# Transformer trunk: RMSNorm, retention, pooling mixer, grouped top-2 experts, final norm

A Trainium2 kernel in raw Bass, and a series of changes to it. Each change is traced through the code, then its result is given.

The kernel runs a sequence of phases over 16 tiles of 128 tokens: a norm with transpose, retention, an output projection, routing with expert layers, a pooling mixer and a final norm. Each phase opens a `Scope` with its own on-chip tensors and semaphores, and gives each engine that it uses its own instruction stream. Sync and gpsimd issue the DMAs, tensor does matmuls and transposes, scalar does activations and high-part splits, vector does elementwise work, and gpsimd computes the inverse roots. Helpers such as `skewed`, `pairs` and `staggered` put the work of neighbouring tiles into one loop step, with many buffers reused through two or four slots. Inside a phase, counting semaphores order the engines: a consumer of tile data waits for a count derived from its tile index, and a producer waits, directly or through a chain of other waits, for the reader of the slot that it overwrites.

## The inputs

The reference program's inputs, by name, type and shape:

~~~text
x: float32 [1, 2048, 1024]
norm_mix: float32 [2, 1024]
norm_ffn: float32 [2, 1024]
ret_w_in: float32 [1, 1024, 6144]
ret_w_out: float32 [1, 2048, 1024]
pool_w: float32 [1, 4, 256, 256]
pool_scale: float32 [1, 1024]
moe_w_group: float32 [2, 1024, 4]
moe_b_group: float32 [2, 4]
moe_w_expert: float32 [2, 1024, 32]
moe_b_expert: float32 [2, 4, 8]
moe_w_gate: float32 [2, 32, 1024, 256]
moe_w_up: float32 [2, 32, 1024, 256]
moe_w_down: float32 [2, 32, 256, 1024]
final_norm: float32 [1024]
~~~

## The kernel

This version passes the check below. Parts that the changes do not touch are left out, as marked.

~~~python
from contextlib import ExitStack
import numpy as np
import concourse.bass as bass
from concourse import mybir
F32 = mybir.dt.float32
F32R = mybir.dt.float32r
I32 = mybir.dt.int32
ALU = mybir.AluOpType
ACT = mybir.ActivationFunctionType
AX = mybir.AxisListType
P = 128
SEQ = 2048
D = 1024
DC = D // P
TILES = SEQ // P
EPS = 1e-6
HEADS = 4
DK = D // HEADS
DV = 2 * DK
VDIM = HEADS * DV
VC = VDIM // P
CHUNK = 64
ROPE_BASE = 10000.0
WINDOWS = (2, 4, 8, 16)
REACH = max(WINDOWS)
PG = len(WINDOWS)
PGD = D // PG
GROUPS = 4
PER_GROUP = 8
EXPERTS = GROUPS * PER_GROUP
TOPK = 2
FF = 256
FC = FF // P
ROUTES = GROUPS + EXPERTS
BLOCKS = SEQ * TOPK // P + EXPERTS
BIG = 1e30
def ds(start, size):
    return bass.ds(start, size)
def three_pass(pe, out, x_hi, x_lo, w_hi, w_lo, first, last):
    pe.matmul(out, x_hi, w_hi, start=first, stop=False)
    pe.matmul(out, x_hi, w_lo, start=False, stop=False)
    return pe.matmul(out, x_lo, w_hi, start=False, stop=last)
def skewed(eng, n, front, back, unroll):
    def step(t, slot, more=True):
        if more:
            front(t + 1, (slot + 1) % unroll)
        back(t, slot)
    front(0, 0)
    with eng.Fori(0, n // unroll - 1) as i:
        for slot in range(unroll):
            step(unroll * i + slot, slot)
    for slot in range(unroll):
        step(n - unroll + slot, slot, slot < unroll - 1)
def pairs(eng, n, step):
    with eng.Fori(0, n // 2) as i:
        step(2 * i, 0)
        step(2 * i + 1, 1)
class Scope:
    def __init__(self, nc, tag, past):
        self.nc, self.tag, self.ctx, self.ticks = nc, tag, ExitStack(), {}
        self.sems, self.past = [], past
    def __enter__(self):
        self.ctx.__enter__()
        return self
    def __exit__(self, *a):
        self.ctx.__exit__(*a)
        if self.past:
            for sem in self.past[-1].sems:
                self.nc.release_semaphore(sem)
        self.past.append(self)
    def clear_before(self, eng):
        for sem in self.past[-1].sems:
            eng.sem_clear(sem)
    def sb(self, name, shape, dt=F32):
        return self.ctx.enter_context(self.nc.sbuf_tensor(f"{self.tag}_{name}", shape, dt))
    def slots(self, name, n, shape, dt=F32):
        t = self.sb(name, [shape[0], n] + shape[1:], dt)
        return [t[:, i] for i in range(n)]
    def ps(self, name, shape, dt=F32):
        return self.ctx.enter_context(self.nc.psum_tensor(f"{self.tag}_{name}", shape, dt))
    def sem(self, name):
        self.sems.append(self.nc.alloc_semaphore(f"{self.tag}_{name}"))
        return self.sems[-1]
    def passed(self, eng):
        eng.sem_inc(self.ticks[eng.engine], 1)
    def block(self):
# ... lines 87 to 89 left out
def moe_phase(nc, past, tag, h, w_gate, w_up, w_down, y_rows, token_of_row, block_of_expert, ident):
    with Scope(nc, tag, past) as s:
# ... lines 92 to 136 left out
        CHUNKS = 6
        HI_ORDER = (4, 0, 5, 1, 2, 3)
# ... lines 139 to 148 left out
        HI, LO = (gu_hi, dn_hi), (gu_lo, dn_lo)
# ... lines 150 to 167 left out
        def _(sp):
            def load(e, par, wait):
                if wait:
                    sp.wait_ge(gu_split, 4 * (e - 1))
                sp.dma_start(raw_gate[par][:, :, :], w_gate[e].rearrange("(c p) f -> p c f", p=P)
                             ).then_inc(gate_landed[par], 16)
                sp.dma_start(raw_up[par][:, :, :], w_up[e].rearrange("(c p) f -> p c f", p=P)
                             ).then_inc(up_landed[par], 16)
                if wait:
                    sp.wait_ge(dn_split, 2 * (e - 1))
                sp.dma_start(raw_down[par][:, :, :], w_down[e].rearrange("(c p) d -> p c d", p=P)
                             ).then_inc(down_landed[par], 16)
            load(0, 0, False)
            load(1, 1, False)
            with sp.Fori(1, EXPERTS // 2) as i:
                load(2 * i, 0, True)
                load(2 * i + 1, 1, True)
# ... lines 185 to 188 left out
            def gather(b):
                if not (isinstance(b, int) and b == 0):
                    pool.wait_ge(xT_ready, 2 * b)
                pool.tensor_copy(row_index[:, :], token_of_row[:, ds(b, 1)]).then_inc(index_ready, 1)
                pool.wait_ge(index_ready, 1)
                pool.wait_ge(index_ready, b + 1)
                pool.indirect_dma_start(
                    out=rows[:, :], out_offset=None, in_=h[:, :],
                    in_offset=bass.IndirectOffsetOnAxis(ap=row_index[:, 0:1], axis=0),
                ).then_inc(rows_landed, 16)
# ... lines 199 to 203 left out
            def step(b, fill=lambda: None):
                gather(b + 2)
                fill()
                pool.wait_ge(y_left, b + 1)
                pool.wait_ge(y_right, b + 1)
                pool.wait_ge(y_stored, 16 * b)
                pool.sem_inc(y_free, 1)
                pool.dma_start(y_rows[ds(b * P, P), :], y[:, ds(b % 2, 1), :].rearrange("p a d -> p (a d)")
                               ).then_inc(y_stored, 16)
# ... lines 213 to 224 left out
            def split_w(e, pair, par, k):
                act.wait_ge(landed[k][par], 16 * (pair + 1))
                act.activation(chunk(HI, par, k), chunk(None, par, k), ACT.Copy).then_inc(w_hi_ready, 1)
            def split_x(b, j):
                act.wait_ge(xT_ready, 2 * b + j + 1)
                c = slice(4 * j, 4 * j + 4)
                act.activation(x_hi[:, c, :], ps_x[:, c, :], ACT.Copy).then_inc(x_hi_ready, 1)
# ... lines 232 to 264 left out
        def _(dve):
            def split_w(e, par, k):
                dve.wait_ge(w_hi_ready, CHUNKS * e + HI_ORDER.index(k) + 1)
                dve.tensor_tensor(chunk(LO, par, k), chunk(None, par, k),
                                  chunk(HI, par, k).bitcast(F32), ALU.subtract).then_inc(gu_split, 1)
            def split_x(b, j):
                c = slice(4 * j, 4 * j + 4)
                dve.wait_ge(x_hi_ready, 2 * b + j + 1)
                dve.tensor_tensor(x_lo[:, c, :], ps_x[:, c, :], x_hi[:, c, :].bitcast(F32),
                                  ALU.subtract).then_inc(x_split, 1)
            def block(b, fill):
                for j in range(FC):
# ... lines 277 to 279 left out
                for j in range(FC):
                    dve.wait_ge(hT_hi_ready, 2 * b + j + 1)
                    dve.tensor_tensor(hT_lo[:, j, :], ps_hT[j][:, 0:P], hT_hi[:, j, :].bitcast(F32),
                                      ALU.subtract).then_inc(hT_split, 1)
                    split_x(b + 1, j)
                for k in range(2, 4):
# ... lines 286 to 302 left out
        def _(pe):
# ... lines 304 to 309 left out
            def block(e, par, b):
# ... lines 311 to 318 left out
                for j in range(FC):
                    pe.wait_ge(hid_ready, 2 * b + j + 1)
                    pe.transpose(ps_hT[j][:, 0:P], hid[:, j, :], ident[:, :]).then_inc(hT_ready, 1)
                    if j == 0:
                        transpose_rows(b + 1)
# ... lines 324 to 333 left out
                            last.then_inc(y_summed, 1)
            def expert(e, par, more):
                over_blocks(pe, e, lambda b: block(e, par, b), lambda b: block(e, par, b),
                            ready=(gu_split, 4 * (e + 1)))
            transpose_rows(0)
            over_experts(pe, expert)
def norm_transpose_phase(nc, past, x, gain, hT, ident, ident_table):
    with Scope(nc, "norm0", past) as s:
        gain_b = s.sb("gain_b", [P, D])
        x_in = s.slots("x_in", 4, [P, D])
        square = s.sb("square", [P, D])
        sumsq = s.slots("sumsq", 2, [P, 1])
        mean_eps = s.slots("mean_eps", 2, [P, 1])
        power = s.sb("power", [P, 1])
        rstd = s.slots("rstd", 2, [P, 1])
        hn = s.slots("hn", 2, [P, D])
        ps_t = [s.ps(f"ps_t{i}", [P, DC, P]) for i in range(2)]
        ident_landed = s.sem("ident_landed")
        gain_landed = s.sem("gain_landed")
        x_landed = [s.sem(f"x_landed{i}") for i in range(4)]
        power_set = s.sem("power_set")
        sumsq_ready = s.sem("sumsq_ready")
        mean_ready = s.sem("mean_ready")
        rstd_ready = s.sem("rstd_ready")
        hn_ready = s.sem("hn_ready")
# ... lines 359 to 362 left out
        H = DC // 2
        @blk.sync
        def _(sp):
            def load(t, slot):
                if not isinstance(t, int):
                    sp.wait_ge(hn_ready, t - 3)
                sp.dma_start(x_in[slot][:, :], x[ds(t * P, P), :]).then_inc(x_landed[slot], 16)
            for t in range(4):
                load(t, t)
                if t == 0:
                    sp.dma_start(gain_b[:, :], gain.rearrange("(a d) -> a d", a=1).to_broadcast([P, D])
                                 ).then_inc(gain_landed, 16)
                    sp.dma_start(ident[:, :], ident_table).then_inc(ident_landed, 16)
            with sp.Fori(1, TILES // 4) as i:
                for slot in range(4):
                    load(4 * i + slot, slot)
        @blk.gpsimd
        def _(pool):
            pool.memset(power[:, :], -0.5).then_inc(power_set, 1)
            pool.wait_ge(power_set, 1)
            def step(t, par):
                pool.wait_ge(sumsq_ready, t + 1)
                s.passed(pool)
                pool.tensor_scalar(mean_eps[par][:, :], sumsq[par][:, :], 1.0 / D, EPS,
                                   ALU.mult, ALU.add).then_inc(mean_ready, 1)
                pool.wait_ge(mean_ready, t + 1)
                pool.tensor_tensor(rstd[par][:, :], mean_eps[par][:, :], power[:, :],
                                   ALU.pow).then_inc(rstd_ready, 1)
            pairs(pool, TILES, step)
        @blk.scalar
        def _(act):
            def front(t, slot):
                par = slot % 2
                act.wait_ge(x_landed[slot], 4 * (t - slot) + 16)
                act.wait_ge(sumsq_ready, t)
                if not isinstance(t, int) or t >= 2:
                    act.wait_ge(rstd_ready, t - 1)
                act.activation(square[:, :], x_in[slot][:, :], ACT.Square,
                               accum_out=sumsq[par][:, :]).then_inc(sumsq_ready, 1)
            def back(t, slot):
                par = slot % 2
                act.wait_ge(transposed, t + 1)
                s.passed(act)
                act.activation(hT[:, 0:H, ds(t * P, P)], ps_t[par][:, 0:H, :], ACT.Copy).then_inc(left_copied, 1)
            skewed(act, TILES, front, back, 4)
        @blk.vector
        def _(dve):
            dve.wait_ge(gain_landed, 16)
            def front(t, slot):
                par = slot % 2
                dve.wait_ge(rstd_ready, t + 1)
                if not isinstance(t, int) or t >= 2:
                    dve.wait_ge(transposed, t - 1)
                dve.scalar_tensor_tensor(out=hn[par][:, :], in0=x_in[slot][:, :], scalar=rstd[par][:, 0:1],
                                         in1=gain_b[:, :], op0=ALU.mult, op1=ALU.mult).then_inc(hn_ready, 1)
            def back(t, slot):
                par = slot % 2
                dve.wait_ge(transposed, t + 1)
                dve.tensor_copy(hT[:, H:DC, ds(t * P, P)], ps_t[par][:, H:DC, :]).then_inc(right_copied, 1)
            skewed(dve, TILES, front, back, 4)
        @blk.tensor
        def _(pe):
            def step(t, par):
                pe.wait_ge(hn_ready, t + 1)
                if not isinstance(t, int) or t >= 2:
                    pe.wait_ge(left_copied, t - 1)
                    pe.wait_ge(right_copied, t - 1)
                for c in range(DC):
                    last = pe.transpose(ps_t[par][:, c, :], hn[par][:, c * P:(c + 1) * P], ident[:, :])
                last.then_inc(transposed, 1)
            pe.wait_ge(ident_landed, 16)
            step(0, 0)
            step(1, 1)
            with pe.Fori(1, TILES // 2) as i:
                step(2 * i, 0)
                step(2 * i + 1, 1)
def retention_phase(nc, past, hT, w_in, rope, decay, mask, qk_rows, gate_rows, y_rows, ident, expert_rows):
    with Scope(nc, "ret", past) as s:
        raw = s.sb("raw", [P, DC, 512])
        w_hi = s.slots("w_hi", 2, [P, DC, 512], F32R)
        w_lo = s.slots("w_lo", 2, [P, DC, 512], F32R)
        x_hi = s.slots("x_hi", 2, [P, DC, P], F32R)
        x_lo = s.slots("x_lo", 2, [P, DC, P], F32R)
        gate = s.slots("gate", 2, [P, DV])
        rope_in = s.slots("rope_in", 2, [P, 3, P])
# ... lines 448 to 504 left out
        T = TILES
        FIRST_SPARE = SEQ * TOPK
        ZR = (BLOCKS * P - FIRST_SPARE) // (HEADS * T)
        QK, GATE, VALUE = KINDS = range(3)
        HB = (T // 2) // 2
        def passes(eng, body):
            with eng.Fori(0, HEADS // 2) as hp:
                for hh in range(2):
                    for kind in KINDS:
                        after = 2 * hp + 1 if hh == 0 else 2 - 2 * hp
                        body(kind, 2 * hp + hh, 6 * hp + 3 * hh + kind, (3 * hh + kind) % 2, after)
        def over_tiles(eng, tile, half):
            with eng.Fori(0, HB) as i:
                tile(2 * i, 0, i, True)
# ... lines 519 to 527 left out
        def _(sp):
            sp.dma_start(decay_sb[:, :], decay).then_inc(consts_landed, 16)
            sp.dma_start(mask_sb[:, :, :], mask).then_inc(consts_landed, 16)
            def load_half(kind, h, j):
                rows = w_in[j * (D // 2):(j + 1) * (D // 2), :].rearrange("(c p) n -> p c n", p=P)
                c = slice(4 * j, 4 * j + 4)
                if kind == QK:
                    sp.dma_start(raw[:, c, 0:DK], rows[:, :, ds(h * DK, DK)]).then_inc(raw_landed[j], 16)
                    sp.dma_start(raw[:, c, DK:2 * DK], rows[:, :, ds(D + h * DK, DK)]).then_inc(raw_landed[j], 16)
                else:
                    base = 2 * D + (VDIM if kind == GATE else 0)
                    sp.dma_start(raw[:, c, :], rows[:, :, ds(base + h * DV, DV)]).then_inc(raw_landed[j], 32)
            def load_rope(t, par, used):
                if used is not None:
                    sp.wait_ge(rope_parts, used)
                sp.dma_start(rope_in[par][:, :, :], rope[ds(t * P, P), :].rearrange("p (a d) -> p a d", a=3)
                             ).then_inc(rope_landed[par], 16)
            load_half(QK, 0, 0)
            load_half(QK, 0, 1)
            sp.wait_ge(zeros_set, 1)
            for j in range(2):
                sp.wait_ge(w_split, 8 * (j + 1))
                load_half(GATE, 0, j)
            load_rope(0, 0, None)
            load_rope(1, 1, None)
            def one_pass(kind, h, p, slot, after):
                def half(j):
                    sp.wait_ge(w_split, T * (p + 1) + 8 * (j + 1))
                    s.passed(sp)
                    load_half((kind + 2) % 3, h if kind == QK else after, j)
                    s.passed(sp)
                def load_qk(t, par):
                    g = h * T + t
                    sp.dma_start(qk_in[par][:, :, :].rearrange("p a d -> p (a d)"),
                                 qk_rows[ds(g * P, P), :]).then_inc(qk_landed[par], 16)
                def load_gate(t, par):
                    g = h * T + t
                    sp.dma_start(gate[par][:, :], gate_rows[ds(g * P, P), :]).then_inc(gate_landed[par], 16)
                def tile(t, par, i, more):
                    g, G = h * T + t, p * T + t
                    if kind == GATE:
                        sp.wait_ge(consumed, G + 2)
                        sp.dma_start(gate_rows[ds(g * P, P), :], gate[par][:, :]).then_inc(gate_stored[par], 16)
                    elif kind == QK:
                        sp.wait_ge(roped, g + 1)
# ... lines 573 to 575 left out
                    else:
                        sp.wait_ge(y_ready, g + 1)
                        sp.dma_start(y_rows[ds(t * P, P), ds(h * DV, DV)], y_out[par][:, :]).then_inc(y_stored[par], 16)
                        sp.dma_start(expert_rows[ds(FIRST_SPARE + g * ZR, ZR), :].rearrange("r (a n) -> (r a) n", a=2),
                                     zeros[0:2 * ZR, :]).then_inc(zeros_stored, 16)
# ... lines 581 to 595 left out
                    load_gate(1, 1)
                over_tiles(sp, tile, half)
            passes(sp, one_pass)
            for i in range(2):
                sp.wait_ge(y_stored[i], 8 * T * HEADS)
                sp.wait_ge(rope_landed[i], 8 * T * HEADS + 16)
                sp.wait_ge(raw_landed[i], 32 * (3 * HEADS + 2))
            sp.wait_ge(zeros_stored, 16 * T * HEADS)
        @blk.gpsimd
        def _(pool):
            s.clear_before(pool)
            pool.memset(zeros[:, :], 0.0).then_inc(zeros_set, 1)
            pool.memset(power[:, :], -0.5).then_inc(power_set, 1)
            pool.wait_ge(power_set, 1)
            with pool.Fori(0, HEADS * T) as g:
                pool.wait_ge(mean_ready, g + 1)
                s.passed(pool)
                pool.tensor_scalar(var_eps[:, :], mean_var[:, 1:2], 1.0, EPS, ALU.mult, ALU.add).then_inc(var_ready, 1)
                pool.wait_ge(var_ready, g + 1)
                pool.tensor_tensor(rstd[:, :], var_eps[:, :], power[:, :], ALU.pow).then_inc(rstd_ready, 1)
        def w_chunk(buf, i, par):
            return buf[:, ds(i, 1), par * 256:(par + 1) * 256]
        @blk.scalar
        def _(act):
            act.wait_ge(power_set, 1)
            act.activation(warm[:, :], power[:, :], ACT.Silu).then_inc(consumed, 1)
            act.wait_ge(consts_landed, 32)
            def split_w(slot, i, par):
                act.activation(w_chunk(w_hi[slot], i, par), w_chunk(raw, i, par), ACT.Copy).then_inc(w_hi_ready, 1)
            def split_x(t, par):
                act.activation(x_hi[par][:, :, :], hT[:, :, ds(t * P, P)], ACT.Copy).then_inc(x_hi_ready, 1)
            for j in range(2):
                act.wait_ge(raw_landed[j], 32)
                with act.Fori(4 * j, 4 * j + 4) as i:
                    split_w(0, i, 0)
                    split_w(0, i, 1)
            split_x(0, 0)
            def one_pass(kind, h, p, slot, after):
                def tile(t, par, i, more):
                    g, G = h * T + t, p * T + t
                    act.wait_ge(projected, G)
                    s.passed(act)
                    split_x(0 if isinstance(t, int) and t == T - 1 else t + 1, 1 - par)
                    split_w(1 - slot, i, par)
                    if kind == VALUE:
                        act.wait_ge(qk_transposed, g + 1)
                        act.wait_ge(mixed, g)
                        act.activation(qkT[:, :, :], ps_t[:, :, :], ACT.Copy).then_inc(qkT_ready, 1)
                    act.wait_ge(projected, G + 1)
                    if kind == GATE:
                        act.wait_ge(gate_stored[par], 8 * (g - par))
                        act.activation(gate[par][:, :], ps_p[par][:, :], ACT.Silu).then_inc(consumed, 1)
                    elif kind == QK:
# ... lines 649 to 652 left out
                        act.activation(qk_dec[:, 1, :, :].rearrange("p b d -> p (b d)"), ps_p[par][:, DK:2 * DK],
                                       ACT.Copy, scale=decay_sb[:, ds(3 * h + 1, 1)]).then_inc(consumed, 1)
                    else:
                        act.wait_ge(outer_ready, g)
                        act.activation(value[:, :], ps_p[par][:, :], ACT.Copy).then_inc(consumed, 1)
                def half(j):
                    if j == 0:
                        act.wait_ge(raw_landed[1], 32 * (p + 2))
                if kind == GATE:
                    act.wait_ge(y_ready, T * h)
                act.wait_ge(raw_landed[0], 32 * (p + 2))
                over_tiles(act, tile, half)
            passes(act, one_pass)
        @blk.vector
        def _(dve):
            dve.wait_ge(consts_landed, 32)
            def split_w(slot, i, par):
                dve.tensor_tensor(w_chunk(w_lo[slot], i, par), w_chunk(raw, i, par),
                                  w_chunk(w_hi[slot], i, par).bitcast(F32), ALU.subtract).then_inc(w_split, 1)
            def split_x(t, par):
                dve.tensor_tensor(x_lo[par][:, :, :], hT[:, :, ds(t * P, P)], x_hi[par][:, :, :].bitcast(F32),
                                  ALU.subtract).then_inc(x_split, 1)
            with dve.Fori(0, DC) as i:
                dve.wait_ge(w_hi_ready, 2 * i + 1)
                split_w(0, i, 0)
                dve.wait_ge(w_hi_ready, 2 * i + 2)
                split_w(0, i, 1)
            dve.wait_ge(x_hi_ready, 1)
            split_x(0, 0)
            def rope_tile(h, t, par, G):
                g = h * T + t
                dve.wait_ge(roped, g)
                dve.wait_ge(consumed, G + 2)
                dve.wait_ge(rope_landed[par], 8 * (g - par) + 16)
                dve.wait_ge(qk_stored[par], 8 * (g - par))
                rp, out = rope_in[par], qk_out[par]
# ... lines 689 to 697 left out
            def retain_tile(h, t, par):
# ... lines 699 to 709 left out
                dve.scalar_tensor_tensor(out=state[:, :, :], in0=state[:, :, :], scalar=decay_sb[:, ds(3 * h + 2, 1)],
                                         in1=ps_state[:, :, :], op0=ALU.mult, op1=ALU.add).then_inc(state_ready, 1)
                dve.wait_ge(rstd_ready, g + 1)
                dve.tensor_scalar(normed[:, :], ps_o[:, :], mean_var[:, 0:1], rstd[:, 0:1],
                                  ALU.subtract, ALU.mult).then_inc(normed_ready, 1)
                dve.wait_ge(normed_ready, g + 1)
                dve.wait_ge(gate_landed[par], 8 * (g - par) + 16)
                dve.wait_ge(y_stored[par], 8 * (g - par))
                dve.tensor_tensor(y_out[par][:, :], normed[:, :], gate[par][:, :], ALU.mult).then_inc(y_ready, 1)
            def one_pass(kind, h, p, slot, after):
# ... lines 720 to 723 left out
                def tile(t, par, i, more):
                    G = p * T + t
                    dve.wait_ge(x_hi_ready, G + 2)
                    split_x(0 if isinstance(t, int) and t == T - 1 else t + 1, 1 - par)
                    dve.wait_ge(w_hi_ready, G + T + 1)
                    split_w(1 - slot, i, par)
                    if kind == QK:
# ... lines 731 to 736 left out
        def _(pe):
            def one_pass(kind, h, p, slot, after):
                def tile(t, par, i, more):
# ... lines 740 to 768 left out
                    last.then_inc(outer_ready, 1)
                pe.wait_ge(w_split, T * (p + 1))
                s.passed(pe)
                over_tiles(pe, tile, lambda j: None)
# ... lines 773 to 814 left out
    def wait_consts(self, eng):
        eng.wait_ge(self.consts, 80)
# ... lines 817 to 869 left out
def staggered(eng, step, stages):
    def which(i):
        return [0 <= i - k < TILES for k in range(stages)]
    lead = stages - 1
    n = (TILES - lead - 2) // 2
    for i in range(lead):
        step(i, i % 2, which(i))
    with eng.Fori(0, n) as j:
        step(2 * j + lead, lead % 2, [True] * stages)
        step(2 * j + lead + 1, (lead + 1) % 2, [True] * stages)
    for i in range(lead + 2 * n, TILES + stages - 1):
        step(i, i % 2, which(i))
def output_projection_phase(nc, past, x, y_rows, w_out, gain, router, bias, x_rows, h_rows, logits, ident):
    with Scope(nc, "outp", past) as s:
# ... lines 884 to 905 left out
        NG = VC // 4
# ... lines 907 to 918 left out
            def step(i, par, has):
                if has[0] and not (isinstance(i, int) and i == 0):
                    sp.wait_ge(y_transposed, NG * i)
                    load_y(i, 1)
                if has[1]:
                    t = i - 1
                    if not (isinstance(t, int) and t == 0):
                        sp.wait_ge(tail.xn_ready, t)
                    sp.dma_start(x_in[:, :], x[ds(t * P, P), :]).then_inc(x_landed, 16)
                if has[2]:
                    tail.store_h(sp, i - 2)
                if has[0] and not (isinstance(i, int) and i >= TILES - 1):
                    sp.wait_ge(y_transposed, NG * i + 2)
                    load_y(i + 1, 0)
                if has[1]:
                    tail.store_x(sp, t, 1 - par)
# ... lines 935 to 937 left out
        def _(pool):
            s.clear_before(pool)
            pool.memset(power[:, :], -0.5).then_inc(power_set, 1)
            pool.wait_ge(power_set, 1)
            with pool.Fori(0, TILES) as t:
                tail.invert(pool, t, power[:, :])
        @blk.scalar
        def _(act):
            def w_parts():
                for c in range(VC):
                    act.wait_ge(w_landed[c % len(raw)], 16 * (c // len(raw) + 1))
                    act.activation(w_hi[:, c, :], raw[c % len(raw)], ACT.Copy).then_inc(w_hi_ready, 1)
            def step(i, par, has):
                for k in range(NG):
                    if has[0]:
                        if k == 0 and not (isinstance(i, int) and i == 0):
                            act.wait_ge(out_ready, i - 1)
                        act.wait_ge(y_transposed, NG * i + k + 1)
                        act.activation(yT_hi[par][:, 4 * k:4 * k + 4, :], ps_yt[k % 2][:, :, :], ACT.Copy
                                       ).then_inc(y_hi_ready, 1)
                    if has[2] and k in (1, 2):
                        tail.copy_half(act, i - 2, k - 1)
                if has[1]:
                    tail.square(act, i - 1, 1 - par)
                if isinstance(i, int) and i == 0:
                    w_parts()
            staggered(act, step, 4)
# ... lines 965 to 973 left out
            def step(i, par, has):
                for k in range(NG):
                    if has[0]:
                        dve.wait_ge(y_hi_ready, NG * i + k + 1)
                        c = slice(4 * k, 4 * k + 4)
                        dve.tensor_tensor(yT_lo[par][:, c, :], ps_yt[k % 2][:, :, :], yT_hi[par][:, c, :].bitcast(F32),
                                          ALU.subtract).then_inc(y_split, 1)
                    if has[2] and k == 0:
                        tail.norm(dve, i - 2, par)
                    if has[3] and k == 0:
                        tail.keep_logits(dve, i - 3)
                if has[1]:
                    t = i - 1
                    dve.wait_ge(out_ready, t + 1)
                    dve.wait_ge(x_landed, 16 * (t + 1))
                    tail.xn_free(dve, t, 1 - par)
                    dve.tensor_tensor(tail.xn[1 - par][:, :], ps_out[1 - par][:, :], x_in[:, :], ALU.add
                                      ).then_inc(tail.xn_ready, 1)
                if isinstance(i, int) and i == 0:
                    w_parts()
# ... lines 994 to 1027 left out
def dispatch_phase(nc, past, tag, logits, consts, weight, row_of_token, token_of_row, block_of_expert):
    T = TILES
# ... lines 1030 to 1077 left out
        def _(sp):
            for dst, src in ((c_upper[:, :], consts["upper"]), (c_ones[:, :], consts["ones"]),
                             (c_iota[:, :], consts["iota"]), (c_token[:, :], consts["token"]),
                             (c_step[:, 0, :], consts["step"]), (c_rank[:, 0, :], consts["rank"])):
                sp.dma_start(dst, src).then_inc(consts_landed, 16)
        @blk.gpsimd
        def _(pool):
            s.clear_before(pool)
        @blk.scalar
        def _(act):
            act.wait_ge(shifted, 1)
            act.activation(e4[:, :, :], d4[:, :, :], ACT.Exp).then_inc(exps_ready, 1)
            act.wait_ge(gap_ready, 1)
            act.activation(ratio[:, :, :], ratio[:, :, :], ACT.Exp).then_inc(ratio_ready, 1)
# ... lines 1092 to 1198 left out
class Combine:
    def __init__(self, s, x_rows, y_rows, weight, row_of_token, gain):
# ... lines 1201 to 1219 left out
        self.rstd2_ready = s.sem("rstd2_ready")
    def load_gain(self, sp):
        sp.dma_start(self.gain2_b[:, :], self.gain.rearrange("(a d) -> a d", a=1).to_broadcast([P, D])
                     ).then_inc(self.gain_landed, 16)
    def load(self, sp, t, par):
        if not (isinstance(t, int) and t < 2):
            sp.wait_ge(self.half_ready, t - 1)
        sp.dma_start(self.x_res[par][:, :], self.x_rows[ds(t * P, P), :]).then_inc(self.x2_landed[par], 16)
    def gather(self, pool, t, par):
        if not (isinstance(t, int) and t == 0):
            pool.wait_ge(self.picked_landed[1 - par], 16 * (t + par))
            if not (isinstance(t, int) and t < 2):
                pool.wait_ge(self.x2_ready, t - 1)
            self.s.passed(pool)
        pool.tensor_copy(self.index[:, :], self.row_of_token[:, :, ds(t, 1)].rearrange("p k a -> p (k a)")
                         ).then_inc(self.index_ready, 1)
        pool.wait_ge(self.index_ready, 1)
        pool.sem_clear(self.index_ready)
        for k in range(TOPK):
            pool.indirect_dma_start(
                out=self.picked[par][k][:, :], out_offset=None, in_=self.y_rows[:, :],
                in_offset=bass.IndirectOffsetOnAxis(ap=self.index[:, k:k + 1], axis=0),
            ).then_inc(self.picked_landed[par], 16)
    def add(self, dve, t, par):
        dve.wait_ge(self.x2_landed[par], 8 * (t - par) + 16)
        dve.wait_ge(self.picked_landed[par], 16 * (t - par) + 32)
        for k in range(TOPK):
            if k:
# ... lines 1248 to 1253 left out
    def square(self, act, t, par):
# ... lines 1255 to 1257 left out
        act.activation(self.squares[:, :], self.x2[par][:, :], ACT.Square, accum_out=self.sumsq2[:, :]
                       ).then_inc(self.sumsq2_ready, 1)
    def invert(self, pool, t, power, used):
        pool.wait_ge(self.sumsq2_ready, t + 1)
        if not (isinstance(t, int) and t == 0):
# ... lines 1263 to 1266 left out
        pool.wait_ge(self.mean2_ready, t + 1)
        pool.tensor_tensor(self.rstd2[:, :], self.mean_eps2[:, :], power, ALU.pow).then_inc(self.rstd2_ready, 1)
    def norm(self, dve, t, par, out, done):
        dve.wait_ge(self.rstd2_ready, t + 1)
        dve.scalar_tensor_tensor(out=out, in0=self.x2[par][:, :], scalar=self.rstd2[:, 0:1],
                                 in1=self.gain2_b[:, :], op0=ALU.mult, op1=ALU.mult).then_inc(done, 1)
def pool_phase(nc, past, x_in_rows, y_rows, weight, row_of_token, gain_mix, windows, w_pool, scale,
               gain, router, bias, x_rows, h_rows, logits, ident):
    with Scope(nc, "pool", past) as s:
# ... lines 1276 to 1290 left out
        pooled_copied = s.sem("pooled_copied")
        mixed = s.sem("mixed")
        scaled_ready = s.sem("scaled_ready")
        blk = s.block()
        @blk.sync
        def _(sp):
            comb.load(sp, 0, 0)
            comb.load_gain(sp)
            sp.wait_ge(comb.picked_landed[0], 32)
            sp.dma_start(band[:, :, :], windows).then_inc(consts_landed, 16)
            sp.dma_start(w_sb[:, :, :], w_pool.rearrange("g (c p) n -> p (g c) n", p=P)).then_inc(consts_landed, 16)
            sp.dma_start(scale_b[:, :], scale.rearrange("(a d) -> a d", a=1).to_broadcast([P, D])
                         ).then_inc(consts_landed, 16)
            tail.load_consts(sp)
            def step(i, par, has):
                if has[0] and not (isinstance(i, int) and i >= TILES - 1):
                    comb.load(sp, i + 1, 1 - par)
                if has[2]:
                    tail.store_h(sp, i - 2)
                if has[1]:
                    tail.store_x(sp, i - 1, 1 - par)
            staggered(sp, step, 4)
            tail.drain_stores(sp)
        @blk.gpsimd
        def _(pool):
            s.clear_before(pool)
            pool.memset(power[:, :], -0.5).then_inc(power_set, 1)
            pool.wait_ge(power_set, 1)
            comb.gather(pool, 0, 0)
            comb.gather(pool, 1, 1)
            def step(i, par, has):
                if has[0]:
                    comb.invert(pool, i, power[:, :], hp_ready)
                    if not (isinstance(i, int) and i >= TILES - 2):
                        comb.gather(pool, i + 2, par)
                if has[1]:
                    tail.invert(pool, i - 1, power[:, :])
            staggered(pool, step, 4)
        @blk.scalar
        def _(act):
            def step(i, par, has):
                if has[0]:
                    comb.square(act, i, par)
                if has[1]:
                    act.wait_ge(pooled, i)
                    if not (isinstance(i, int) and i == 1):
                        act.wait_ge(mixed, i - 1)
                    act.activation(pooledT[:, :, :], ps_pt[:, :, :], ACT.Copy).then_inc(pooled_copied, 1)
                if has[2]:
                    tail.copy_half(act, i - 2, 0)
                    tail.copy_half(act, i - 2, 1)
                if has[1]:
                    tail.square(act, i - 1, 1 - par)
            staggered(act, step, 4)
        @blk.vector
        def _(dve):
            dve.wait_ge(comb.gain_landed, 16)
            def step(i, par, has):
                if isinstance(i, int) and i == 1:
                    dve.wait_ge(consts_landed, 48)
                    tail.wait_consts(dve)
                if has[0]:
                    if not (isinstance(i, int) and i < 2):
                        dve.wait_ge(tail.xn_ready, i - 1)
                        dve.wait_ge(hp_ready, i - 1)
                    comb.add(dve, i, par)
                if has[2]:
                    tail.norm(dve, i - 2, par)
                if has[0]:
                    if not (isinstance(i, int) and i < 2):
                        dve.wait_ge(pooled, i)
                    comb.norm(dve, i, par, hp[par][:, :], hp_ready)
                if has[3]:
                    tail.keep_logits(dve, i - 3)
                if has[1]:
                    t, q = i - 1, 1 - par
                    dve.wait_ge(mixed, t + 1)
                    dve.wait_ge(tail.xn_ready, t)
                    dve.tensor_tensor(scaled[:, :], ps_y[:, :], scale_b[:, :], ALU.mult).then_inc(scaled_ready, 1)
                    dve.wait_ge(scaled_ready, t + 1)
                    tail.xn_free(dve, t, q)
                    dve.tensor_tensor(tail.xn[q][:, :], scaled[:, :], comb.x2[q][:, :], ALU.add
                                      ).then_inc(tail.xn_ready, 1)
            staggered(dve, step, 4)
        @blk.tensor
        def _(pe):
            pe.wait_ge(consts_landed, 48)
            def step(i, par, has):
                if isinstance(i, int) and i == 2:
                    tail.wait_consts(pe)
                if has[1]:
                    t, q = i - 1, 1 - par
                    first = isinstance(t, int) and t == 0
                    pe.wait_ge(hp_ready, t + 1)
                    if not first:
                        pe.wait_ge(pooled_copied, t)
# ... lines 1387 to 1409 left out
            staggered(pe, step, 4)
def final_phase(nc, past, x_in_rows, y_rows, weight, row_of_token, gain, out):
    with Scope(nc, "final", past) as s:
        comb = Combine(s, x_in_rows, y_rows, weight, row_of_token, gain)
# ... lines 1414 to 1420 left out
        def _(sp):
            comb.load_gain(sp)
            comb.load(sp, 0, 0)
            def step(i, par, has):
                if has[0] and not (isinstance(i, int) and i >= TILES - 1):
                    comb.load(sp, i + 1, 1 - par)
                if has[1]:
                    sp.wait_ge(y_ready, i)
                    sp.dma_start(out[ds((i - 1) * P, P), :], y[1 - par][:, :]).then_inc(y_stored[1 - par], 16)
            staggered(sp, step, 2)
            for i in range(2):
                sp.wait_ge(y_stored[i], 8 * TILES)
        @blk.gpsimd
        def _(pool):
            s.clear_before(pool)
            pool.memset(power[:, :], -0.5).then_inc(power_set, 1)
            pool.wait_ge(power_set, 1)
            comb.gather(pool, 0, 0)
            comb.gather(pool, 1, 1)
            def step(i, par, has):
                if has[0]:
                    comb.invert(pool, i, power[:, :], y_ready)
                    if not (isinstance(i, int) and i >= TILES - 2):
                        comb.gather(pool, i + 2, par)
            staggered(pool, step, 2)
        @blk.scalar
        def _(act):
            def step(i, par, has):
                if has[0]:
                    comb.square(act, i, par)
            staggered(act, step, 2)
        @blk.vector
        def _(dve):
            dve.wait_ge(comb.gain_landed, 16)
            def norm(t, par):
                dve.wait_ge(y_stored[par], 8 * (t - par))
                comb.norm(dve, t, par, y[par][:, :], y_ready)
            def step(i, par, has):
                if has[0]:
                    if not (isinstance(i, int) and i < 2):
                        dve.wait_ge(y_ready, i - 1)
                    comb.add(dve, i, par)
                if has[1]:
                    norm(i - 1, 1 - par)
            staggered(dve, step, 2)
def trunk(nc, a, c, out):
    x = a["x"].rearrange("b s d -> (b s) d")
    out = out.rearrange("b s d -> (b s) d")
    def scratch(name, shape):
        return nc.dram_tensor(name, shape, F32).ap()
# ... lines 1471 to 1477 left out
    with ExitStack() as ctx:
        def sb(name, shape, dt=F32):
            return ctx.enter_context(nc.sbuf_tensor(name, shape, dt))
        ident = sb("ident", [P, P])
        logits = sb("logits", [P, TILES, ROUTES])
        weight = sb("weight", [P, TOPK, TILES])
        row_of_token = sb("row_of_token", [P, TOPK, TILES], I32)
        token_of_row = sb("token_of_row", [P, BLOCKS + 2], I32)
        block_of_expert = sb("block_of_expert", [1, EXPERTS + 1], I32)
        with ExitStack() as head:
            hT = head.enter_context(nc.sbuf_tensor("hT", [P, DC, SEQ], F32))
            norm_transpose_phase(nc, past, x, a["norm_mix"][0], hT, ident, c["ident"])
            retention_phase(nc, past, hT, a["ret_w_in"][0], c["rope"], c["decay"], c["mask"],
                            qk_rows, gate_rows, ret_rows, ident, expert_rows)
        def router(layer):
            return ((a["moe_w_group"][layer], a["moe_w_expert"][layer]),
                    (a["moe_b_group"][layer], a["moe_b_expert"][layer]))
        def experts(layer):
            dispatch_phase(nc, past, f"disp{layer}", logits, c, weight, row_of_token, token_of_row, block_of_expert)
            moe_phase(nc, past, f"moe{layer}", h_rows[layer], a["moe_w_gate"][layer], a["moe_w_up"][layer],
# ... lines 1498 to 1538 left out
_INS = ["x", "norm_mix", "norm_ffn", "ret_w_in", "ret_w_out", "pool_w", "pool_scale", "moe_w_group",
        "moe_b_group", "moe_w_expert", "moe_b_expert", "moe_w_gate", "moe_w_up", "moe_w_down", "final_norm"]
def kernel(**inputs):
# ... lines 1542 to 1545 left out
    def declare(name, array):
        arrays[name] = np.ascontiguousarray(array)
        return nc.dram_tensor(name, arrays[name].shape, mybir.dt.from_np(arrays[name].dtype),
# ... lines 1549 to 1551 left out
    out = nc.dram_tensor("out_y", (1, SEQ, D), F32, kind="ExternalOutput").ap()
# ... lines 1553 to 1556 left out
~~~

## The check

Each version is built for the chip and then run in the instruction-level simulator with its race detector on. The run must end, and the outputs must be finite and agree with the reference within bounds. A version can fail by a data race (a PSUM bank conflict among them), a semaphore race, a deadlock, NaN or inf, wrong values, a read of memory that it has not written, or a refusal by the build. The simulator fills memory that was never written with NaN and refuses most reads of bytes that still belong to an earlier tile.

## Change 1, to the kernel above

~~~diff
--- before.py
+++ after.py
@@ -40,17 +40,18 @@
     pe.matmul(out, x_hi, w_hi, start=first, stop=False)
     pe.matmul(out, x_hi, w_lo, start=False, stop=False)
     return pe.matmul(out, x_lo, w_hi, start=False, stop=last)
-def skewed(eng, n, front, back, unroll):
+def skewed(eng, n, front, back, unroll, depth):
+    for t in range(depth):
+        front(t, t % unroll)
     def step(t, slot, more=True):
         if more:
-            front(t + 1, (slot + 1) % unroll)
+            front(t + depth, (slot + depth) % unroll)
         back(t, slot)
-    front(0, 0)
     with eng.Fori(0, n // unroll - 1) as i:
         for slot in range(unroll):
             step(unroll * i + slot, slot)
     for slot in range(unroll):
-        step(n - unroll + slot, slot, slot < unroll - 1)
+        step(n - unroll + slot, slot, slot < unroll - depth)
 def pairs(eng, n, step):
     with eng.Fori(0, n // 2) as i:
         step(2 * i, 0)
@@ -404,7 +405,7 @@
                 act.wait_ge(transposed, t + 1)
                 s.passed(act)
                 act.activation(hT[:, 0:H, ds(t * P, P)], ps_t[par][:, 0:H, :], ACT.Copy).then_inc(left_copied, 1)
-            skewed(act, TILES, front, back, 4)
+            skewed(act, TILES, front, back, 4, 2)
         @blk.vector
         def _(dve):
             dve.wait_ge(gain_landed, 16)
@@ -419,7 +420,7 @@
                 par = slot % 2
                 dve.wait_ge(transposed, t + 1)
                 dve.tensor_copy(hT[:, H:DC, ds(t * P, P)], ps_t[par][:, H:DC, :]).then_inc(right_copied, 1)
-            skewed(dve, TILES, front, back, 4)
+            skewed(dve, TILES, front, back, 4, 1)
         @blk.tensor
         def _(pe):
             def step(t, par):
~~~

The change gives `skewed` a `depth` argument, so the scalar engine runs `front` two tiles ahead of `back` in `norm_transpose_phase` while the vector engine stays one ahead. Two things are to be checked: whether `sumsq[par]` is rewritten only after gpsimd has read the value of two tiles earlier, and whether `rstd[par]` is rewritten only after the `hn` instruction of two tiles earlier has read it.

Scalar's `front` for tile t writes `sumsq[par]` behind `act.wait_ge(rstd_ready, t - 1)`. That count means that gpsimd's `ALU.pow` of tile t - 2 has completed. The `pow` itself stood behind a `mean_ready` wait, so the `tensor_scalar` that read `sumsq` of tile t - 2 had completed too. This place holds.

For tile 2, gpsimd writes `rstd[0]` once `sumsq_ready` and `mean_ready` have reached 3. The earlier reader of `rstd[0]` is vector's `hn` instruction of tile 0. With depth 2, scalar's order is front 0, front 1, front 2, back 0. Front 2 waits for `x_landed[2]`, for `sumsq_ready` at 2 and for `rstd_ready` at 1, which says that `rstd[0]` was written, not that it was read. Scalar's first wait on `transposed` stands in back 0, behind front 2.

Vector may still be held at `dve.wait_ge(gain_landed, 16)` while scalar and gpsimd run through tile 2. In general front t follows back t - 3, which covers the `hn` of tile t - 3, whereas two slots need tile t - 2. The write to `rstd[0]` is unordered against its read.

Verdict: it fails with a data race.

Result: the version failed with a data race.

~~~text
RaceCondition: Single-core race (core 0)
WRITE(norm0_rstd) without proper synchronization with prior op READ(norm0_rstd) which is DVE instruction #1, but this WRITE is only synchronized with DVE instructions through #0.
Prior Instruction I-249 : DVE TensorScalarPtr wait:S[norm0_rstd_ready]>=1 out=[dt.float32@norm0_hn_set:[[2048, 128], [1, 1024]]] in=[dt.float32@norm0_x_in_set:[[4096, 128], [1, 1024]], dt.float32@norm0_rstd_set:[[2, 128], [1, 1]], dt.float32@norm0_gain_b_set:[[1024, 128], [1, 1024]]] op0=AluOpType.mult reverse0=False op1=AluOpType.mult reverse1=False apply_transpose=False is_tensor_scalar_addr=False is_scalar_tensor_tensor=True is_tensor_tensor_scan=False negate_second_output=False  update:S[norm0_hn_ready]++1
[cut]
~~~

## Change 2, to the kernel above

~~~diff
--- before.py
+++ after.py
@@ -40,21 +40,18 @@
     pe.matmul(out, x_hi, w_hi, start=first, stop=False)
     pe.matmul(out, x_hi, w_lo, start=False, stop=False)
     return pe.matmul(out, x_lo, w_hi, start=False, stop=last)
-def skewed(eng, n, front, back, unroll):
+def skewed(eng, n, front, back, unroll, depth):
+    for t in range(depth):
+        front(t, t % unroll)
     def step(t, slot, more=True):
         if more:
-            front(t + 1, (slot + 1) % unroll)
+            front(t + depth, (slot + depth) % unroll)
         back(t, slot)
-    front(0, 0)
     with eng.Fori(0, n // unroll - 1) as i:
         for slot in range(unroll):
             step(unroll * i + slot, slot)
     for slot in range(unroll):
-        step(n - unroll + slot, slot, slot < unroll - 1)
-def pairs(eng, n, step):
-    with eng.Fori(0, n // 2) as i:
-        step(2 * i, 0)
-        step(2 * i + 1, 1)
+        step(n - unroll + slot, slot, slot < unroll - depth)
 class Scope:
     def __init__(self, nc, tag, past):
         self.nc, self.tag, self.ctx, self.ticks = nc, tag, ExitStack(), {}
@@ -342,10 +339,10 @@
         gain_b = s.sb("gain_b", [P, D])
         x_in = s.slots("x_in", 4, [P, D])
         square = s.sb("square", [P, D])
-        sumsq = s.slots("sumsq", 2, [P, 1])
-        mean_eps = s.slots("mean_eps", 2, [P, 1])
+        sumsq = s.slots("sumsq", 4, [P, 1])
+        mean_eps = s.slots("mean_eps", 4, [P, 1])
         power = s.sb("power", [P, 1])
-        rstd = s.slots("rstd", 2, [P, 1])
+        rstd = s.slots("rstd", 4, [P, 1])
         hn = s.slots("hn", 2, [P, D])
         ps_t = [s.ps(f"ps_t{i}", [P, DC, P]) for i in range(2)]
         ident_landed = s.sem("ident_landed")
@@ -380,31 +377,31 @@
         def _(pool):
             pool.memset(power[:, :], -0.5).then_inc(power_set, 1)
             pool.wait_ge(power_set, 1)
-            def step(t, par):
+            def step(t, slot):
                 pool.wait_ge(sumsq_ready, t + 1)
                 s.passed(pool)
-                pool.tensor_scalar(mean_eps[par][:, :], sumsq[par][:, :], 1.0 / D, EPS,
+                pool.tensor_scalar(mean_eps[slot][:, :], sumsq[slot][:, :], 1.0 / D, EPS,
                                    ALU.mult, ALU.add).then_inc(mean_ready, 1)
                 pool.wait_ge(mean_ready, t + 1)
-                pool.tensor_tensor(rstd[par][:, :], mean_eps[par][:, :], power[:, :],
+                pool.tensor_tensor(rstd[slot][:, :], mean_eps[slot][:, :], power[:, :],
                                    ALU.pow).then_inc(rstd_ready, 1)
-            pairs(pool, TILES, step)
+            with pool.Fori(0, TILES // 4) as i:
+                for slot in range(4):
+                    step(4 * i + slot, slot)
         @blk.scalar
         def _(act):
             def front(t, slot):
                 par = slot % 2
                 act.wait_ge(x_landed[slot], 4 * (t - slot) + 16)
                 act.wait_ge(sumsq_ready, t)
-                if not isinstance(t, int) or t >= 2:
-                    act.wait_ge(rstd_ready, t - 1)
                 act.activation(square[:, :], x_in[slot][:, :], ACT.Square,
-                               accum_out=sumsq[par][:, :]).then_inc(sumsq_ready, 1)
+                               accum_out=sumsq[slot][:, :]).then_inc(sumsq_ready, 1)
             def back(t, slot):
                 par = slot % 2
                 act.wait_ge(transposed, t + 1)
                 s.passed(act)
                 act.activation(hT[:, 0:H, ds(t * P, P)], ps_t[par][:, 0:H, :], ACT.Copy).then_inc(left_copied, 1)
-            skewed(act, TILES, front, back, 4)
+            skewed(act, TILES, front, back, 4, 2)
         @blk.vector
         def _(dve):
             dve.wait_ge(gain_landed, 16)
@@ -413,13 +410,13 @@
                 dve.wait_ge(rstd_ready, t + 1)
                 if not isinstance(t, int) or t >= 2:
                     dve.wait_ge(transposed, t - 1)
-                dve.scalar_tensor_tensor(out=hn[par][:, :], in0=x_in[slot][:, :], scalar=rstd[par][:, 0:1],
+                dve.scalar_tensor_tensor(out=hn[par][:, :], in0=x_in[slot][:, :], scalar=rstd[slot][:, 0:1],
                                          in1=gain_b[:, :], op0=ALU.mult, op1=ALU.mult).then_inc(hn_ready, 1)
             def back(t, slot):
                 par = slot % 2
                 dve.wait_ge(transposed, t + 1)
                 dve.tensor_copy(hT[:, H:DC, ds(t * P, P)], ps_t[par][:, H:DC, :]).then_inc(right_copied, 1)
-            skewed(dve, TILES, front, back, 4)
+            skewed(dve, TILES, front, back, 4, 1)
         @blk.tensor
         def _(pe):
             def step(t, par):
~~~

The change runs the scalar engine's squares two tiles ahead, gives `sumsq`, `mean_eps` and `rstd` four slots each, and drops the `rstd_ready` wait in the scalar `front`. Two things are to be checked: whether the remaining waits keep `sumsq[slot]` intact until gpsimd has read it, and whether each `rstd[slot]` is read by its `hn` instruction before gpsimd writes that slot again.

Scalar issues front t in the step of tile t - 2, behind back t - 3, whose wait asks for `transposed` at t - 2. Tensor raises that count for tile t - 3 only after `hn_ready` has reached t - 2, so the `hn` instructions through tile t - 3 have completed. The `hn` of tile t - 4 waited for `rstd_ready` at t - 3, and that `pow` stood behind `mean_ready`, so gpsimd had read `sumsq` of tile t - 4. With four slots that is exactly the value front t overwrites, and tiles 0 to 3 fill fresh slots. The first place holds without the dropped wait.

Gpsimd writes `rstd[slot]` for tile t after `pool.wait_ge(sumsq_ready, t + 1)`, hence after front t. The slot's last reader is the `hn` of tile t - 4, through `scalar=rstd[slot][:, 0:1]`, and the same chain puts it before front t. `mean_eps[slot]` is covered as well, because the `pow` of tile t - 4 precedes that `hn`.

No circle arises: front t needs the load of tile t, which waits for `hn_ready` at t - 3, a count met before back t - 3 ends.

Verdict: it passes the check.

Result: the version passed the check.

## Change 3, on top of change 2

~~~diff
--- before.py
+++ after.py
@@ -1291,9 +1291,8 @@
         blk = s.block()
         @blk.sync
         def _(sp):
+            comb.load_gain(sp)
             comb.load(sp, 0, 0)
-            comb.load_gain(sp)
-            sp.wait_ge(comb.picked_landed[0], 32)
             sp.dma_start(band[:, :, :], windows).then_inc(consts_landed, 16)
             sp.dma_start(w_sb[:, :, :], w_pool.rearrange("g (c p) n -> p (g c) n", p=P)).then_inc(consts_landed, 16)
             sp.dma_start(scale_b[:, :], scale.rearrange("(a d) -> a d", a=1).to_broadcast([P, D])
@@ -1306,7 +1305,7 @@
                     tail.store_h(sp, i - 2)
                 if has[1]:
                     tail.store_x(sp, i - 1, 1 - par)
-            staggered(sp, step, 4)
+            staggered(sp, step, 3)
             tail.drain_stores(sp)
         @blk.gpsimd
         def _(pool):
@@ -1314,15 +1313,14 @@
             pool.memset(power[:, :], -0.5).then_inc(power_set, 1)
             pool.wait_ge(power_set, 1)
             comb.gather(pool, 0, 0)
-            comb.gather(pool, 1, 1)
             def step(i, par, has):
                 if has[0]:
+                    if not (isinstance(i, int) and i >= TILES - 1):
+                        comb.gather(pool, i + 1, 1 - par)
                     comb.invert(pool, i, power[:, :], hp_ready)
-                    if not (isinstance(i, int) and i >= TILES - 2):
-                        comb.gather(pool, i + 2, par)
                 if has[1]:
                     tail.invert(pool, i - 1, power[:, :])
-            staggered(pool, step, 4)
+            staggered(pool, step, 3)
         @blk.scalar
         def _(act):
             def step(i, par, has):
~~~

In `pool_phase` the change issues each `comb.gather` one tile ahead and before `comb.invert`, removes sync's `picked_landed[0]` wait, and runs sync and gpsimd with three stages. Two things are to be checked: whether `comb.gather(pool, i + 1, 1 - par)` waits only on work that can finish before `comb.invert` of tile `i`, and whether the `band`, `w_sb` and `scale_b` loads are safe without that wait.

In the version it starts from, gpsimd's order is `comb.invert` of i - 1, gather of i + 1, `tail.invert` of i - 2, `comb.invert` of i. Now the middle two are exchanged and nothing else moves. The gather's waits, `picked_landed` of tile i and `x2_ready` at i, were already met ahead of `comb.invert` of i. The rows of tile i + 1 are awaited by `comb.add` in vector's step i + 1, behind `comb.norm` of tile i, which needs `rstd2_ready` at i + 1 from `comb.invert` of i. `tail.invert` of i - 2 already preceded that invert, so it cannot need the gather it now precedes. The first place holds.

The three loads read `windows`, `w_pool` and `scale`, and add 16 each to `consts_landed`. Vector and tensor wait for 48, the full sum, before using them. The removed wait counted rows landing in `picked`, which these loads do not touch, and `comb.load_gain` and `comb.load` of tile 0 already ran with no wait in front. `tail.load_consts` moves up with them, and vector and tensor wait for 80 in `wait_consts`. `s.clear_before(pool)` clears the semaphores of `past[-1]`, which `__exit__` releases only when this scope closes, so an early increment is not erased. Three stages still cover steps 0 to 17.

Verdict: it passes the check.

Result: the version passed the check.

## Change 4, on top of change 2

~~~diff
--- before.py
+++ after.py
@@ -334,7 +334,7 @@
                             ready=(gu_split, 4 * (e + 1)))
             transpose_rows(0)
             over_experts(pe, expert)
-def norm_transpose_phase(nc, past, x, gain, hT, ident, ident_table):
+def norm_transpose_phase(nc, past, x, gain, hT, ident, ident_table, raw, w_first):
     with Scope(nc, "norm0", past) as s:
         gain_b = s.sb("gain_b", [P, D])
         x_in = s.slots("x_in", 4, [P, D])
@@ -346,6 +346,7 @@
         hn = s.slots("hn", 2, [P, D])
         ps_t = [s.ps(f"ps_t{i}", [P, DC, P]) for i in range(2)]
         ident_landed = s.sem("ident_landed")
+        raw_landed = s.sem("raw_landed")
         gain_landed = s.sem("gain_landed")
         x_landed = [s.sem(f"x_landed{i}") for i in range(4)]
         power_set = s.sem("power_set")
@@ -373,6 +374,9 @@
             with sp.Fori(1, TILES // 4) as i:
                 for slot in range(4):
                     load(4 * i + slot, slot)
+            for src, cols in w_first:
+                sp.dma_start(raw[:, :, cols], src).then_inc(raw_landed, 16)
+            sp.wait_ge(raw_landed, 16 * len(w_first))
         @blk.gpsimd
         def _(pool):
             pool.memset(power[:, :], -0.5).then_inc(power_set, 1)
@@ -433,9 +437,8 @@
             with pe.Fori(1, TILES // 2) as i:
                 step(2 * i, 0)
                 step(2 * i + 1, 1)
-def retention_phase(nc, past, hT, w_in, rope, decay, mask, qk_rows, gate_rows, y_rows, ident, expert_rows):
+def retention_phase(nc, past, hT, w_in, rope, decay, mask, qk_rows, gate_rows, y_rows, ident, expert_rows, raw):
     with Scope(nc, "ret", past) as s:
-        raw = s.sb("raw", [P, DC, 512])
         w_hi = s.slots("w_hi", 2, [P, DC, 512], F32R)
         w_lo = s.slots("w_lo", 2, [P, DC, 512], F32R)
         x_hi = s.slots("x_hi", 2, [P, DC, P], F32R)
@@ -539,8 +542,6 @@
                     sp.wait_ge(rope_parts, used)
                 sp.dma_start(rope_in[par][:, :, :], rope[ds(t * P, P), :].rearrange("p (a d) -> p a d", a=3)
                              ).then_inc(rope_landed[par], 16)
-            load_half(QK, 0, 0)
-            load_half(QK, 0, 1)
             sp.wait_ge(zeros_set, 1)
             for j in range(2):
                 sp.wait_ge(w_split, 8 * (j + 1))
@@ -596,7 +597,7 @@
             for i in range(2):
                 sp.wait_ge(y_stored[i], 8 * T * HEADS)
                 sp.wait_ge(rope_landed[i], 8 * T * HEADS + 16)
-                sp.wait_ge(raw_landed[i], 32 * (3 * HEADS + 2))
+                sp.wait_ge(raw_landed[i], 32 * (3 * HEADS + 1))
             sp.wait_ge(zeros_stored, 16 * T * HEADS)
         @blk.gpsimd
         def _(pool):
@@ -616,17 +617,15 @@
         def _(act):
             act.wait_ge(power_set, 1)
             act.activation(warm[:, :], power[:, :], ACT.Silu).then_inc(consumed, 1)
-            act.wait_ge(consts_landed, 32)
             def split_w(slot, i, par):
                 act.activation(w_chunk(w_hi[slot], i, par), w_chunk(raw, i, par), ACT.Copy).then_inc(w_hi_ready, 1)
             def split_x(t, par):
                 act.activation(x_hi[par][:, :, :], hT[:, :, ds(t * P, P)], ACT.Copy).then_inc(x_hi_ready, 1)
-            for j in range(2):
-                act.wait_ge(raw_landed[j], 32)
-                with act.Fori(4 * j, 4 * j + 4) as i:
-                    split_w(0, i, 0)
-                    split_w(0, i, 1)
+            for i in range(4):
+                act.activation(w_hi[0][:, 2 * i:2 * i + 2, :], raw[:, 2 * i:2 * i + 2, :], ACT.Copy
+                               ).then_inc(w_hi_ready, T // 4)
             split_x(0, 0)
+            act.wait_ge(consts_landed, 32)
             def one_pass(kind, h, p, slot, after):
                 def tile(t, par, i, more):
                     g, G = h * T + t, p * T + t
@@ -654,28 +653,27 @@
                         act.activation(value[:, :], ps_p[par][:, :], ACT.Copy).then_inc(consumed, 1)
                 def half(j):
                     if j == 0:
-                        act.wait_ge(raw_landed[1], 32 * (p + 2))
+                        act.wait_ge(raw_landed[1], 32 * (p + 1))
                 if kind == GATE:
                     act.wait_ge(y_ready, T * h)
-                act.wait_ge(raw_landed[0], 32 * (p + 2))
+                act.wait_ge(raw_landed[0], 32 * (p + 1))
                 over_tiles(act, tile, half)
             passes(act, one_pass)
         @blk.vector
         def _(dve):
-            dve.wait_ge(consts_landed, 32)
             def split_w(slot, i, par):
                 dve.tensor_tensor(w_chunk(w_lo[slot], i, par), w_chunk(raw, i, par),
                                   w_chunk(w_hi[slot], i, par).bitcast(F32), ALU.subtract).then_inc(w_split, 1)
             def split_x(t, par):
                 dve.tensor_tensor(x_lo[par][:, :, :], hT[:, :, ds(t * P, P)], x_hi[par][:, :, :].bitcast(F32),
                                   ALU.subtract).then_inc(x_split, 1)
-            with dve.Fori(0, DC) as i:
-                dve.wait_ge(w_hi_ready, 2 * i + 1)
-                split_w(0, i, 0)
-                dve.wait_ge(w_hi_ready, 2 * i + 2)
-                split_w(0, i, 1)
+            for i in range(4):
+                dve.wait_ge(w_hi_ready, T // 4 * (i + 1))
+                dve.tensor_tensor(w_lo[0][:, 2 * i:2 * i + 2, :], raw[:, 2 * i:2 * i + 2, :],
+                                  w_hi[0][:, 2 * i:2 * i + 2, :].bitcast(F32), ALU.subtract).then_inc(w_split, T // 4)
             dve.wait_ge(x_hi_ready, 1)
             split_x(0, 0)
+            dve.wait_ge(consts_landed, 32)
             def rope_tile(h, t, par, G):
                 g = h * T + t
                 dve.wait_ge(roped, g)
@@ -1483,9 +1481,12 @@
         block_of_expert = sb("block_of_expert", [1, EXPERTS + 1], I32)
         with ExitStack() as head:
             hT = head.enter_context(nc.sbuf_tensor("hT", [P, DC, SEQ], F32))
-            norm_transpose_phase(nc, past, x, a["norm_mix"][0], hT, ident, c["ident"])
+            raw = head.enter_context(nc.sbuf_tensor("raw", [P, DC, 2 * DK], F32))
+            w_rows = a["ret_w_in"][0].rearrange("(c p) n -> p c n", p=P)
+            qk_first = [(w_rows[:, :, i * D:i * D + DK], slice(i * DK, (i + 1) * DK)) for i in range(2)]
+            norm_transpose_phase(nc, past, x, a["norm_mix"][0], hT, ident, c["ident"], raw, qk_first)
             retention_phase(nc, past, hT, a["ret_w_in"][0], c["rope"], c["decay"], c["mask"],
-                            qk_rows, gate_rows, ret_rows, ident, expert_rows)
+                            qk_rows, gate_rows, ret_rows, ident, expert_rows, raw)
         def router(layer):
             return ((a["moe_w_group"][layer], a["moe_w_expert"][layer]),
                     (a["moe_b_group"][layer], a["moe_b_expert"][layer]))
~~~

The change loads the first query and key weights into a shared `raw` during `norm_transpose_phase` and splits them in `retention_phase` with four larger instructions per engine. Two things are to be checked: whether the lowered `raw_landed` thresholds match the loads `retention_phase` still issues, and whether the `T // 4` increments of `w_hi_ready` and `w_split` release each waiter only after its part of `raw` is processed.

Each `load_half` adds 32 to `raw_landed[j]`: two DMAs of 16 for `QK`, one of 32 otherwise. With the two `QK` preloads gone, each half gets one `GATE` preload and one load per pass. At pass p, 1 + p loads bring the weights split in that pass, which is `32 * (p + 1)`. Twelve passes give 13 loads per half, matching `32 * (3 * HEADS + 1)`. The first weights instead add 2 × 16 in the norm phase, where sync waits for 32 before leaving. `retention_phase` already rests on that phase boundary: scalar's `split_x` reads `hT`, half of which vector wrote in the norm phase, with no wait on that phase's semaphores. The thresholds match.

T is 16, so each large instruction adds 4. Scalar's instruction i covers chunks 2i and 2i + 1, and vector's instruction i waits for `w_hi_ready` at 4(i + 1), just those chunks. Vector's queue is in order, so `w_split` at 8 means chunks 0 to 3 were read by both engines, and 16 means chunks 4 to 7. Sync waits for 8 and 16 before overwriting halves 0 and 1.

Both totals end at 16, which the later waits `G + T + 1` and `T * (p + 1)` assume. `decay_sb` is first used in `one_pass`, behind the moved `consts_landed` waits.

Verdict: it passes the check.

Result: the version passed the check.

## Change 5, on top of change 2

~~~diff
--- before.py
+++ after.py
@@ -410,7 +410,7 @@
                 dve.wait_ge(rstd_ready, t + 1)
                 if not isinstance(t, int) or t >= 2:
                     dve.wait_ge(transposed, t - 1)
-                dve.scalar_tensor_tensor(out=hn[par][:, :], in0=x_in[slot][:, :], scalar=rstd[slot][:, 0:1],
+                dve.scalar_tensor_tensor(out=hn[par][:, :], in0=x_in[slot][:, :], scalar=rstd[par][:, 0:1],
                                          in1=gain_b[:, :], op0=ALU.mult, op1=ALU.mult).then_inc(hn_ready, 1)
             def back(t, slot):
                 par = slot % 2
~~~

The change makes the vector `front` in `norm_transpose_phase` take its scalar from `rstd[par]` instead of `rstd[slot]`, leaving gpsimd's writes by `slot`. Two things are to be checked: whether `rstd[par]` holds the value of tile `t` when the `hn` instruction for that tile reads it, and whether gpsimd's next write to the `rstd` slot being read is ordered after that read.

Gpsimd writes `rstd[slot]`, slots 0 to 3 in turn, and the vector `front` has `par = slot % 2`. For tile 2, `slot` is 2 and `par` is 0. `dve.wait_ge(rstd_ready, t + 1)` passes at 3, when the value of tile 2 stands in `rstd[2]`, while `hn` reads `rstd[0]`, written for tile 0. The value is wrong, but only the comparison after the run has ended would expose that.

The next write to `rstd[0]` is gpsimd's `pow` for tile 4, released by `sumsq_ready` at 5, so by scalar's front 4. Scalar issues front 4 in the step of tile 2, behind back 1, which waited for `transposed` at 2. That count covers the `hn` instructions of tiles 0 and 1. The load of tile 4 waits only for `hn_ready` at 1, the `hn` of tile 0.

Nothing on gpsimd's path to tile 4 therefore waits for the `hn` of tile 2, which now reads that same `rstd[0]`. The chain covers a read four tiles back, not one two tiles back. The write is unordered against the read, a data race met during the run, ahead of any comparison.

Verdict: it fails with a data race.

Result: the version failed with a data race.

~~~text
RaceCondition: Single-core race (core 0)
WRITE(norm0_rstd) without proper synchronization with prior op READ(norm0_rstd) which is DVE instruction #4, but this WRITE is only synchronized with DVE instructions through #2.
Prior Instruction I-286 : DVE TensorScalarPtr wait:S[norm0_transposed]>=R[DVE_tmp_270] out=[dt.float32@norm0_hn_set:[[2048, 128], [1, 1024]]] in=[dt.float32@norm0_x_in_set+2048:[[4096, 128], [1, 1024]], dt.float32@norm0_rstd_set:[[4, 128], [1, 1]], dt.float32@norm0_gain_b_set:[[1024, 128], [1, 1024]]] op0=AluOpType.mult reverse0=False op1=AluOpType.mult reverse1=False apply_transpose=False is_tensor_scalar_addr=False is_scalar_tensor_tensor=True is_tensor_tensor_scan=False negate_second_output=False  update:S[norm0_hn_ready]++1
[cut]
~~~

## Change 6, on top of change 2

~~~diff
--- before.py
+++ after.py
@@ -394,8 +394,10 @@
                 par = slot % 2
                 act.wait_ge(x_landed[slot], 4 * (t - slot) + 16)
                 act.wait_ge(sumsq_ready, t)
+                if not isinstance(t, int) or t >= 2:
+                    act.wait_ge(rstd_ready, t - 1)
                 act.activation(square[:, :], x_in[slot][:, :], ACT.Square,
-                               accum_out=sumsq[slot][:, :]).then_inc(sumsq_ready, 1)
+                               accum_out=sumsq[par][:, :]).then_inc(sumsq_ready, 1)
             def back(t, slot):
                 par = slot % 2
                 act.wait_ge(transposed, t + 1)
~~~

The change makes the scalar `front` in `norm_transpose_phase` accumulate into `sumsq[par]` and restores its `rstd_ready` wait, leaving gpsimd's code as it is. Two things are to be checked: whether the `rstd_ready` wait keeps `sumsq[par]` from being rewritten before the tile two earlier is consumed, and whether every `sumsq[slot]` that gpsimd reads has been written with that tile's sum.

Scalar's front t now writes `sumsq[par]`, slot 0 or 1, behind `act.wait_ge(rstd_ready, t - 1)`. That count is reached when the `pow` of tile t - 2 completes, and the `pow` stood behind `mean_ready`, so the `tensor_scalar` of tile t - 2 had finished its read. Front 2, for instance, rewrites `sumsq[0]` after gpsimd has consumed the sum of tile 0. The rewrite is ordered, and this place holds.

Gpsimd still runs `for slot in range(4)` and passes `sumsq[slot][:, :]` to `tensor_scalar`. Tiles 0 and 1 have `par` equal to `slot`, so their sums are where gpsimd looks. For tile 2, scalar puts the sum in `sumsq[0]` and raises `sumsq_ready` to 3. That releases `pool.wait_ge(sumsq_ready, t + 1)`, and gpsimd reads `sumsq[2]`.

The `accum_out` of front is the only writer of `sumsq`, and its index is 0 or 1. Slots 2 and 3 are allocated by `s.slots("sumsq", 4, [P, 1])` and never written. The semaphore count is right, but the bytes behind it are not: in the first trip gpsimd reads memory that nothing has filled.

Verdict: it reads memory that it has not written, or goes out of bounds.

Result: the version read memory that it had not written, or went out of bounds.

~~~text
RuntimeError: Attempt to read data for sbuf tensor norm0_sumsq (id: 16) accessed memory that's uninitialized
~~~
